# A change to a kernel

A Trainium2 kernel in raw Bass. Each change is traced through the code before it is run; then its result is given, and at the end why.

## The inputs

From the reference program:

~~~python
D_MODEL = 1024
BATCH = 1
SEQ = 256
DEPTH = 1
EPS = 1e-6
GRID_W = 64
D_MIX = D_MODEL
GLA_HEADS = 4
GLA_DK = 64
GLA_DV = 128
GLA_KEY_WIDTH = GLA_HEADS * GLA_DK
GLA_WIDTH = GLA_HEADS * GLA_DV
GLA_GATE_RANK = 16
GLA_GATE_NORM = 16.0
GLA_CHUNK = 64
ATT_HEADS = 8
ATT_KV_HEADS = 2
ATT_HEAD_DIM = 64
ATT_WIDTH = ATT_HEADS * ATT_HEAD_DIM
ATT_KV_WIDTH = ATT_KV_HEADS * ATT_HEAD_DIM
Q_BLOCK = 128
ROPE_THETA = 10000.0
N_GROUPS = 8
EXPERTS_PER_GROUP = 8
N_EXPERTS = N_GROUPS * EXPERTS_PER_GROUP
TOP_K = 2
D_EXPERT = 512
MOE_BLOCK = 128
IN_SIZES = (GLA_KEY_WIDTH, GLA_KEY_WIDTH, GLA_WIDTH, GLA_WIDTH,
            GLA_GATE_RANK, GLA_GATE_RANK,
            ATT_WIDTH, ATT_KV_WIDTH, ATT_KV_WIDTH)
D_IN = 2336
N_MEM = 256
NORM_EPS = 1e-6
NEG_INF = -1e30
MIX_WIDTH = D_MODEL
MOBA_WIDTH = MIX_WIDTH // 2
RET_WIDTH = MIX_WIDTH - MOBA_WIDTH
MOBA_HEAD_DIM = 64
MOBA_HEADS = MOBA_WIDTH // MOBA_HEAD_DIM
MOBA_BLOCK = 256
MOBA_TOPK = 3
MOBA_Q_BLOCK = 32
def setup_inputs(seed=0):
    out = dict(first_inputs(seed))
    for name, value in second_inputs(seed + 1).items():
        if name != "x":
            out[name + "_2"] = value
    return out
def setup_inputs(seed=0):
    import zlib
    import numpy as np
    out = dict(_drawn_inputs(seed))
    spreads = {}
    factors = {'gla_up_fwd_bias': 2.936,
     'gla_out_gain': 3.78,
     'q_norm_gain': 2.859,
     'k_norm_gain': 2.768,
     'b_group': 4.863,
     'b_expert': 5.897,
     'att_out_gain': 4.025,
     'norm2_gain': 2.816}
    for name, (base, spread) in spreads.items():
        noise = np.random.default_rng([zlib.crc32(name.encode()), seed]).standard_normal(out[name].shape)
        drawn = base * np.exp(spread * noise) if base else spread * noise
        out[name] = __import__('jax').numpy.asarray(drawn.astype(out[name].dtype))
    for name, factor in factors.items():
        out[name] = (out[name] * factor).astype(out[name].dtype)
    return out
~~~

## The kernel

This version passes the check below. Parts that the changes do not touch are left out, as marked.

~~~python
from contextlib import ExitStack
import numpy as np
import concourse.bass as bass
from concourse import mybir
F32 = mybir.dt.float32
I32 = mybir.dt.int32
ALU = mybir.AluOpType
ACT = mybir.ActivationFunctionType
AX = mybir.AxisListType
P = 128
SEQ, D = 256, 1024
TT = SEQ // P
KD = D // P
EPS = 1e-6
GLA_H, GLA_DK, GLA_DV, GLA_CHUNK, GLA_RANK = 4, 64, 128, 64, 16
GATE_NORM = 16.0
GQA_H, GQA_KV, HD = 8, 2, 64
NG, EPG, NE, F_EXP = 8, 8, 64, 512
# ... lines 19 to 38 left out
RING, SLOT = 6, 4096
TOK = 32
BATCH = 4
NB = NE // BATCH
MAX_ROUNDS = SEQ // TOK
NEG = -1e30
IN_UNITS = [(C, min(512, D_IN - C)) for C in (1536, 2048, 0, 512, 1024)]
SCRATCH = 5
OUT_G = (6, 7)
# ... lines 48 to 54 stand in the diff
    i = np.arange(P)
    s, t = i[:, None], i[None, :]
    same = (s // GLA_CHUNK) == (t // GLA_CHUNK)
    half = GLA_CHUNK // 2
# ... lines 59 to 62 left out
    cols = {
# ... lines 64 to 68 left out
        "slot": np.tile(np.arange(TOK), (P, 1)),
        "rounds": np.tile(TOK * np.arange(1, MAX_ROUNDS), (P, 1)),
# ... lines 71 to 84 left out
    at, n = {}, 0
    for name, a in cols.items():
        at[name] = (n, n + a.shape[1])
        n += a.shape[1]
    c1 = np.concatenate([np.asarray(a, f) for a in cols.values()], 1)
# ... lines 90 to 111 left out
def build(nc, t_in, consts, out):
    c1_at, c2_at = consts["c1_at"], consts["c2_at"]
    with ExitStack() as ctx:
        def sb(name, cols, dt=F32):
            return ctx.enter_context(nc.sbuf_tensor(name, [P, cols], dt))
        sems, counted = {}, {}
        STAGE_COUNTS = {("n1", "Tv"): 3, ("pm", "tp"): 4, ("n2", "tp"): 3, ("n2", "Ta"): 3, ("n2", "Tv"): 1}
        for signal, stages in (
                ("ss", "n1 mm att n2 fin pm om+pc oc+pf of"),
                ("rstd", "n1 mm gqa att n2 fin pm ret om+pc oc+pf of"),
                ("n", "mix mix2 pc pf"),
                ("tp", "n1 mm mix n2 pm mix2 pc pf"),
                ("Ta", "n1 mm mix n2 pm mix2 pc cmix pf"),
# ... lines 125 to 134 left out
        for signal, counts in (("mm", (10, 4, IN2_MM[6], 4, 9, 9)), ("ev0", (5, 2, IN2_EV[0][6], 2, 3, 3)),
                               ("ev1", (5, 2, IN2_EV[1][6], 2, 6, 6))):
# ... lines 137 to 141 left out
        for signal in ("sc", "nm", "exp", "scaled", "ptp", "PT", "pv"):
            for stage, base in (("gqa", 0), ("moba", 8), ("cross", 14)):
                counted[f"{stage}_{signal}"] = ("attention_" + signal, base, 1)
        for signal, name in (("gs_mm", "sc"), ("gs_tp", "ptp"), ("gs_act", "exp"), ("gs_dve", "PT")):
            counted[signal] = ("attention_" + name, 22, 1)
        for signal, base in (("gu_mm", 0), ("down_mm", 2 * GU_FIRST), ("down_fin", 2 * GU_FIRST + 4)):
            counted[signal] = ("ffn_mm", base, 1)
        for signal, name, base in (("w1_second", "late_in0", 0), ("w1_third", "late_in1", 0),
                                   ("w2_in3", "late_in0", 16), ("w2_in4", "late_in1", 16)):
# ... lines 151 to 180 left out
        for signal in ("moe_g", "moe_gu", "moe_d", "moe_sel"):
            counted[signal] = (signal, 1, 1)
        def S(name):
            name = counted.get(name, (name,))[0]
            if name not in sems:
                sems[name] = ctx.enter_context(nc.semaphore(name))
            return sems[name]
        def at(name, value):
            _, base, stride = counted.get(name, (name, 0, 1))
            return S(name), base + stride * value
        ring = sb("ring", RING * SLOT)
        x = sb("x", TT * D).rearrange("p (t d) -> p t d", t=TT)
        xn = sb("xn", TT * D).rearrange("p (t d) -> p t d", t=TT)
        xT_ = sb("xT", KD * SEQ)
        xT = xT_.rearrange("p (k s) -> p k s", k=KD)
        mix_ = sb("mix", TT * D)
        mix = mix_.rearrange("p (t d) -> p t d", t=TT)
        big = sb("big", 6144)
        aux = sb("aux", 8192)
        c1 = sb("c1", consts["c1"].shape[1])
        c2 = sb("c2", KD * SEQ)
# ... lines 202 to 208 stand in the diff
        def C1(name, lo=0, hi=None):
# ... lines 210 to 214 left out
        ident = C1("ident")
        bank = [ctx.enter_context(nc.psum_tensor(f"bank{i}", [P, 512], F32)) for i in range(8)]
        def kv_of(i4, ch):
            c = 2 * ((ch if i4 < 2 else 3 - ch) // 2) + i4 % 2
# ... lines 219 to 224 stand in the diff
        decay_exp = aux[:, 1024:3072].rearrange("p (i t w c) -> p i t w c", i=4, t=TT, w=2)
# ... lines 226 to 253 left out
        def cut(n):
            cut_at[0] += n
            return big[:, cut_at[0] - n:cut_at[0]]
# ... lines 257 to 268 left out
        picked = cut(2 * NE).rearrange("p (t e) -> p t e", t=TT)
        gate_of = cut(2 * NE).rearrange("p (t e) -> p t e", t=TT)
        place = cut(TT * (NE + BATCH)).rearrange("p (t e) -> p t e", t=TT)
        slots_now = cut(TOK)
        rounds_f = cut(8)
# ... lines 274 to 280 stand in the diff
        ck_rows = big[:, cut_at[0]:cut_at[0] + 2 * D]
        assert cut_at[0] + 2 * D <= 6144
        proj2 = big[:, :].rearrange("p (t c) -> p t c", t=TT)
        xn_flat = xn[:, :, :].rearrange("p t d -> p (t d)")
# ... lines 285 to 288 left out
        CV_COLS = CK_COLS = D // NB
# ... lines 290 to 292 left out
        moe_v = aux[:, 0:2 * D].rearrange("p (t d) -> p t d", t=TT)
        moe_k = aux[:, 6144:8192].rearrange("p (t d) -> p t d", t=TT)
        first_round = gla_gain
        kept_v, kept_k = C1("before"), C1("lower")
# ... lines 297 to 386 left out
        def down_parts(n):
# ... lines 388 to 390 left out
            rows = [down_S[n][:, P * h * i:P * h * (i + 1)].rearrange("p (k s) -> p k s", k=h) for i in range(4)]
# ... lines 392 to 403 left out
        def _(sp):
# ... lines 405 to 407 left out
            for g, (c, n) in enumerate(IN_UNITS):
                src = chunks(t_in["w_in"][0])[:, :, c:c + n]
                dst = slot(g)[:, 0:KD * n].rearrange("p (k c) -> p k c", k=KD)
                if g == 0:
                    for k, signal in enumerate(FIRST_QUARTERS):
                        sp.dma_start(dst[:, 2 * k:2 * k + 2, :], src[:, 2 * k:2 * k + 2, :]).then_inc(S(signal), 16)
# ... lines 414 to 417 left out
            for g in range(RING, PRE_UNITS):
                sp.wait_ge(*at(*slot_read[g - RING]))
# ... lines 420 to 429 stand in the diff
                sp.wait_ge(*at("out_gla", 1))
                sp.dma_start(dst[:, 0:h], w[:, 0:h]).then_inc(S("moe_head"), 16)
                sp.wait_ge(*at("out_mm", TT + 2))
                sp.dma_start(dst[:, h:], w[:, h:]).then_inc(S(f"moe_in{RING - 1}"), 16)
            def last_load(expert):
                w = t_in["w_down"][0, expert].rearrange("e (p k) c -> p (e k) c", p=P)
                dst, h = slot(PRE_UNITS + 2 * RING - 1).rearrange("p (k c) -> p k c", k=4), D // 2
                sp.dma_start(dst[:, :, 0:h], w[:, :, 0:h]).then_inc(S(f"moe_in{RING - 1}"), 16)
# ... lines 438 to 447 stand in the diff
            for u in range(RING):
                if u == RING - 1:
                    split_load(bass.ds(MOE_UNITS[u][1], 1))
                    break
                if PRE_UNITS + u - RING == SCRATCH:
                    sp.wait_ge(*at("gla_o", TT))
# ... lines 454 to 460 stand in the diff
                    sp.wait_ge(*at("rest_mm", 2))
                    sp.wait_ge(*at("gqa_qk", 1))
                    resident(c1[:, dead:dead + D], 7, 1, 0, "ckw_in")
                if PRE_UNITS + u - RING == SCRATCH:
                    sp.wait_ge(*at("mix_n", TT))
                    resident(aux[:, 0:4 * D], 0, 4, D, "cvw_in")
                    resident(aux[:, 7168:8192], 1, 1, 0, "ckw_in")
                    resident(aux[:, 4096:6144], 2, 2, 0, "ckw_in")
                    resident(ck_rows, 4, 2, 0, "ckw_in")
                    sp.wait_ge(*at("out_mm", TT))
                    resident(mix_[:, :], 6, 2, D, "cvw_in")
# ... lines 472 to 493 stand in the diff
                else:
                    last_load(experts_of(NB - 1, u))
            sp.wait_ge(*at("rounds_ready", 1))
# ... lines 497 to 503 stand in the diff
                        else:
                            last_load(experts_of(b, u))
# ... lines 506 to 512 stand in the diff
                if isinstance(src, tuple):
                    for w in range(2):
# ... lines 515 to 524 left out
        def _(pool):
            def load(dst, src, name):
                pool.dma_start(dst, src).then_inc(S(name), 16)
# ... lines 528 to 552 left out
            pool.wait_ge(*at("w1_in0", 16))
            for t in range(TT):
# ... lines 555 to 561 stand in the diff
                pool.tensor_scalar(mem[:, t, :], mem[:, t, :], stat[:, 36 + t:37 + t], None, ALU.mult
                                   ).then_inc(S("mm_n"), 1)
            rstd("gqa", 2 * (GQA_H + GQA_KV), HD, 16, 1)
            pool.wait_ge(*at("mm_tp", TT))
            load(row_gain[:, 1, :], t_in["final_gain"].rearrange("(o d) -> o d", o=1).to_broadcast([P, D]), "finalgain_in")
# ... lines 567 to 578 left out
            pool.tensor_tensor(r8[4], r8[1], rs[5].unsqueeze(2).to_broadcast([P, TT, EPG]), ALU.mult).then_inc(S("pool_chain"), 1)
            pool_chain[0] += 1
            pool.wait_ge(*at("pool_chain", pool_chain[0]))
            pool.tensor_tensor(gate_of.rearrange("p t (g e) -> p t g e", g=NG), rg[2].unsqueeze(3).to_broadcast([P, TT, NG, EPG]),
                               r8[4].unsqueeze(2).to_broadcast([P, TT, NG, EPG]), ALU.mult).then_inc(S("gates"), 1)
# ... lines 584 to 617 left out
        def _(pe):
# ... lines 619 to 909 left out
            def gla_out(t):
# ... lines 911 to 913 left out
                for r in range(2):
# ... lines 915 to 921 left out
                    for di, ch in parts:
                        cc = 64 * (ch % 2)
                        n = ch - 1 if di == 0 else 2 - ch
                        for odd in range(2):
                            o = 64 * odd
                            i = pe.matmul(bank[6 + odd][cc:cc + 64, r * P:(r + 1) * P],
                                          decay_exp[o:o + 64, 2 * di + r, t, 1, cc:cc + 64],
                                          state[o:o + 64, 2 * di + r, n, :], start=False, stop=True,
                                          skip_group_check=True)
# ... lines 931 to 985 left out
            second_rows(1)
# ... lines 987 to 996 stand in the diff
            pe.matmul(bank[5][:, 0:NE], C1("ones"), picked[:, 0, :], start=True, stop=False)
            pe.matmul(bank[7][:, 0:NE], C1("ones"), picked[:, 0, :], start=True, stop=False)
# ... lines 999 to 1004 left out
            pe.matmul(bank[5][:, 0:NE], C1("before"), picked[:, 1, :], start=False, stop=True).then_inc(S("place_mm"), 1)
            pe.matmul(bank[7][:, 0:NE], C1("ones"), picked[:, 1, :], start=False, stop=True).then_inc(S("total_mm"), 1)
# ... lines 1007 to 1009 left out
            for half in range(2):
# ... lines 1011 to 1020 stand in the diff
            with pe.Fori(0, rounds) as c, pe.Fori(0, NB) as b:
                it = c * NB + b
# ... lines 1023 to 1043 stand in the diff
                    if q == 0:
                        pe.wait_ge(*at("cvw_in", 48))
                        pe.wait_ge(*at("moe_v_ev", it + 1))
                    if q == 2:
                        pe.wait_ge(*at("ckw_in", 96))
                    for k in range(KD):
                        i = pe.matmul(bank[4][:, c:c + n], memT[:, k, t * P:(t + 1) * P],
                                      weights[k][:, bass.ds(b * n, n)], start=(k == 0), stop=(k == KD - 1))
                def down(q):
                    arrive("down", q)
                    if q == 1:
                        pe.wait_ge(*at("moe_head", 16))
                    w = slot(PRE_UNITS + MOE_UNITS.index(("down", q))).rearrange("p (k c) -> p k c", k=4)
                    pe.wait_ge(*at("moe_hT", it * BATCH + q + 1))
                    if q >= 2:
                        pe.wait_ge(*at("moe_y_a", it * (2 * BATCH) + 2 * q - 2))
                        pe.wait_ge(*at("moe_y_v", it * (2 * BATCH) + 2 * q - 2))
                    for k in range(4):
                        for m in range(4):
                            i = pe.matmul(bank[6 + q % 2][TOK * m:TOK * (m + 1), 0:SEQ],
                                          hT[:, q % 2, TOK * k:TOK * (k + 1)], w[:, k, SEQ * m:SEQ * (m + 1)],
                                          start=(k == 0), stop=(k == 3), tile_position=(0, TOK * m))
                    i.then_inc(S("moe_d"), 1)
                def down_half(half):
                    q, w = BATCH - 1, slot(PRE_UNITS + 2 * RING - 1).rearrange("p (k c) -> p k c", k=4)
                    if half == 0:
                        arrive("down", q)
                        pe.wait_ge(*at("moe_hT", it * BATCH + q + 1))
                        pe.wait_ge(*at("moe_y_a", it * (2 * BATCH) + 2 * q - 2))
                        pe.wait_ge(*at("moe_y_v", it * (2 * BATCH) + 2 * q - 2))
                    else:
                        pe.wait_ge(*at("moe_y_a", it * (2 * BATCH) + 2 * q))
                        pe.wait_ge(*at("moe_y_v", it * (2 * BATCH) + 2 * q))
# ... lines 1077 to 1083 left out
                    i.then_inc(S("moe_d" if half else "moe_d0"), 1)
                def combine(t, half):
                    pe.wait_ge(*at("moe_y_a", it * (2 * BATCH) + 2 * BATCH - 1 + half))
                    pe.wait_ge(*at("moe_y_v", it * (2 * BATCH) + 2 * BATCH - 1 + half))
                    pe.matmul(bank[2 * t + half][:, :], sel_gateT[:, t * P:(t + 1) * P],
# ... lines 1089 to 1117 stand in the diff
                combine(1, 0)
                combine(0, 1)
# ... lines 1120 to 1133 left out
            for t in range(TT):
                for half in range(2):
                    pe.wait_ge(S("moe_xadd"), rounds * (4 * NB) + 1 + 2 * half + t)
# ... lines 1137 to 1403 left out
            def hidden(j, lo, hi):
                w = post_slot(12 + j // 2).rearrange("p (k w c) -> p k w c", k=KD, w=2)
                for gu in range(2):
                    for k in range(KD):
                        i = pe.matmul(bank[j % 4][:, gu * SEQ + lo:gu * SEQ + hi],
                                      w[:, k, gu, (j % 2) * P:(j % 2 + 1) * P],
                                      xT[:, k, lo:hi], start=(k == 0), stop=(k == KD - 1))
                if hi == SEQ:
                    i.then_inc(S("gu_mm"), 1)
# ... lines 1413 to 1421 left out
            def gate_up_products(i):
                (b11, b12, b21, b22), (t1, t2, t4) = gate_up_parts(i)
                s1, s2, s3, s4 = gs_S
                def block_product(m, left, right, first):
                    for k in range(4):
                        j = pe.matmul(gate_up_bank(i, m), left[:, k, :], right[:, k, :, :], start=(first and k == 0), stop=(k == 3),
                                      skip_group_check=not first)
# ... lines 1429 to 1495 left out
        def _(act):
# ... lines 1497 to 1509 left out
            def evac_T(name, gain=None, dst=xT, tiles=range(TT), b0=(4, 6)):
                for t in tiles:
# ... lines 1512 to 1515 left out
                    else:
                        for k in range(4):
                            i = A(dst[:, k, t * P:(t + 1) * P], src[:, k * P:(k + 1) * P], ACT.Copy,
                                  scale=col_gain[:, gain, k:k + 1])
# ... lines 1520 to 1532 left out
            for t in range(TT):
                act.wait_ge(*at("n1_tp", t + 1))
                for k in range(4):
                    i = A(xT[:, 4 + k, t * P:(t + 1) * P], bank[5 + 2 * t][:, k * P:(k + 1) * P], ACT.Copy,
                          scale=col_gain[:, 0, 4 + k:5 + k])
# ... lines 1538 to 1564 left out
            for di in range(2):
                for ch in range(2):
# ... lines 1567 to 1572 left out
                    A(key_exp[:, i4, :, :].rearrange("p i t c -> p (i t) c")[:, :, o:o + GLA_CHUNK], b[:, :, 0, :], ACT.Exp,
                      scale=-1.0 / GATE_NORM).then_inc(S("sum_exp"), 1)
            for di in range(2):
                act.wait_ge(*at("rest_mm", di + 1))
                A(key_rest[:, di, :, :].rearrange("p t c -> p (t c)"), bank[6 + di][:, :], ACT.Exp,
                  scale=1.0 / GATE_NORM).then_inc(S("rest_exp"), 1)
# ... lines 1579 to 1582 left out
            for r in range(2):
                A(gqa_qT[:, 2 * r:2 * r + 2, :].rearrange("p r s -> p (r s)"), bank[2 + r][:, :], ACT.Copy,
                  scale=HD ** -0.5).then_inc(S("gqa_T"), 1)
# ... lines 1586 to 1625 left out
            def second_evac(half):
                act.wait_ge(*at("n2_tp", 2 + half))
                for k in range(4):
                    i = A(xT[:, 4 * half + k, P:2 * P], bank[6 + half][:, k * P:(k + 1) * P], ACT.Copy,
                          scale=col_gain[:, 5, 4 * half + k:4 * half + k + 1])
                i.then_inc(S("n2_Ta"), 1)
            for t in range(TT):
# ... lines 1633 to 1635 left out
                square("n2", x, 4, xn, t)
                if t == 0:
                    evac_T("n2", 5, tiles=(0,))
# ... lines 1639 to 1659 stand in the diff
            with act.Fori(0, rounds) as c, act.Fori(0, NB) as b:
                it = c * NB + b
                def last_rows(half):
                    act.wait_ge(*at("moe_d" if half else "moe_d0", (it * BATCH + BATCH) if half else it + 1))
                    for m in (0, 2):
                        c0 = 512 * half + P * m
                        i = A(y_batch[TOK * (BATCH - 1):TOK * BATCH, c0:c0 + P],
                              bank[7 - half][TOK * m:TOK * (m + 1), 0:P], ACT.Copy)
# ... lines 1668 to 1698 stand in the diff
                    i = A(xT[:, k, t * P:(t + 1) * P], bank[4 + 2 * t][:, k * P:(k + 1) * P], ACT.Copy,
                          scale=col_gain[:, 1, k:k + 1])
                i.then_inc(S("pm_Ta"), 1)
            for t in range(TT):
                act.wait_ge(S("moe_xadd"), rounds * (4 * NB) + 3 + t)
                square("fin", x, 6, mix, t)
            def evac_even(name, n, dst_of, bank_of, scale=1.0):
                for u in range(n):
                    act.wait_ge(*at(f"{name}_mm", 2 * u + 1))
                    A(dst_of(u), bank_of(u), ACT.Copy, scale=scale).then_inc(S(f"{name}_ev0"), 1)
# ... lines 1709 to 1711 left out
            def in2_first(u):
# ... lines 1713 to 1716 left out
                A(proj2[:, 1, c:c + SEQ], in2_bank[u][0][:, 0:SEQ], ACT.Copy, scale=r[1]).then_inc(S("in2_ev0"), 1)
            def in2_second(u):
                c, r = IN2_UNITS[u], [in2_scale[:, t:t + 1] for t in range(TT)]
                act.wait_ge(*at("in2_mm", IN2_MM[u] + 3))
                A(proj2[:, 0, c:c + SEQ], in2_bank[u][0][:, 0:SEQ], ACT.Copy, scale=r[0]).then_inc(S("in2_ev0"), 1)
            def in2_evac(u):
# ... lines 1723 to 1725 left out
                A(proj2[:, 0, IN2_UNITS[u]:IN2_UNITS[u] + 512], bank[0][:, :], ACT.Copy, scale=in2_scale[:, 0:1]).then_inc(S("in2_ev0"), 1)
# ... lines 1727 to 1745 left out
            for r in range(2):
                act.wait_ge(*at("m_tp", r + 1))
                A(two_chunks(m_qT, r), bank[2 + r][:, :], ACT.Copy, scale=HD ** -0.5).then_inc(S("m_T"), 1)
# ... lines 1749 to 1763 left out
            def gate(t):
# ... lines 1765 to 1776 left out
            def y_half(name, t):
                for u in range(2):
                    act.wait_ge(*at(f"{name}_mm", 2 * u + t + 1 if name == "down" else 2 * t + u + 1))
# ... lines 1780 to 1873 left out
        def _(dve):
# ... lines 1875 to 2103 left out
            V.memset(stat[:, 120:121], 0.0).then_inc(S("moe_xadd"), 4)
            V.memset(stat[:, 122:123], 0.0).then_inc(S("moe_g"), 1)
            V.memset(stat[:, 125:126], 0.0).then_inc(S("moe_gu"), 1)
            V.memset(stat[:, 123:124], 0.0).then_inc(S("moe_d"), 1)
            V.memset(stat[:, 124:125], 0.0).then_inc(S("moe_v_ev"), 1)
            V.memset(stat[:, 126:127], 0.0).then_inc(S("moe_half"), 16 * (NB - 1))
            V.memset(first_round, 2.0)
            V.tensor_scalar(slots_now, C1("slot"), -float(TOK), None, ALU.add).then_inc(S("moe_round"), 1)
# ... lines 2112 to 2115 left out
            def pick(t, between=None):
# ... lines 2117 to 2137 left out
                V.scalar_tensor_tensor(picked[:, t, :].rearrange("p (g e) -> p g e", g=NG),
                                       r8[3][:, t, :].unsqueeze(1).to_broadcast([P, NG, EPG]), 1.5,
                                       group.unsqueeze(2).to_broadcast([P, NG, EPG]), ALU.is_lt, ALU.mult).then_inc(S("picked"), 1)
# ... lines 2141 to 2159 left out
            link(V.tensor_reduce(rs[2][0:1, 0:1], bank[7][0:1, 0:NE], AX.X, ALU.max))
            link(V.tensor_scalar(rounds_f[0:1, 0:7], C1("rounds")[0:1, :], rs[2][0:1, 0:1], 1.0, ALU.is_lt, ALU.add,
                                 accum_out=rounds_f[0:1, 7:8]))
            V.tensor_copy(rounds_i[0:1, 0:1], rounds_f[0:1, 7:8]).then_inc(S("rounds_ready"), 1)
            V.tensor_tensor(rg[0], lg, over(rs[0], NG), ALU.subtract).then_inc(S("route_d"), 1)
# ... lines 2165 to 2174 stand in the diff
            dve.wait_ge(*at("route_e", 2))
# ... lines 2176 to 2178 left out
            V.reciprocal(rs[5], rs[5]).then_inc(S("gate_sum"), 1)
# ... lines 2180 to 2187 stand in the diff
                dve.wait_ge(*at("moe_round", c + 2))
                V.tensor_scalar(first_round, first_round, -1.0, 0.0, ALU.add, ALU.max)
                with dve.Fori(0, NB) as b:
# ... lines 2191 to 2198 left out
                    i.then_inc(S("moe_selg"), 1)
                    dve.wait_ge(*at("moe_xg_mm", it * 2 + 2))
                    dve.wait_ge(*at("moe_selg", it + 1))
                    select(bass.ds(b * BATCH + BATCH, BATCH))
                    def last_rows(half):
                        dve.wait_ge(*at("moe_d" if half else "moe_d0", (it * BATCH + BATCH) if half else it + 1))
                        for m in (1, 3):
                            c0 = 512 * half + P * m
                            i = V.tensor_copy(y_batch[TOK * (BATCH - 1):TOK * BATCH, c0:c0 + P],
                                              bank[7 - half][TOK * m:TOK * (m + 1), 0:P])
                        i.then_inc(S("moe_y_v"), 1)
                    def add(n):
                        half, t = n // 2, n % 2
# ... lines 2212 to 2237 stand in the diff
                        add(n)
            def evac_odd(name, n, dst_of, bank_of, scale=None):
                for u in range(n):
                    dve.wait_ge(*at(f"{name}_mm", 2 * u + 2))
                    if scale is None:
# ... lines 2243 to 2248 left out
            for t in range(TT):
                dve.wait_ge(*at("pm_tp", 2 * t + 2))
                V.tensor_tensor(xT[:, 4:8, t * P:(t + 1) * P], bank[5 + 2 * t][:, :].rearrange("p (k s) -> p k s", k=4),
                                col_gain[:, 1, 4:8].unsqueeze(2).to_broadcast([P, 4, P]), ALU.mult).then_inc(S("pm_Tv"), 1)
            dve.wait_ge(*at("moe_xadd", rounds * (4 * NB) + 4))
# ... lines 2254 to 2682 left out
def kernel(**inputs):
# ... lines 2684 to 2686 left out
    arrays, t_in = {}, {}
# ... lines 2688 to 2691 left out
        t_in[name] = dram(f"in_{name}_dram", np.ascontiguousarray(inputs[name]))
    c1, c1_at, c2, c2_at, mask = shape_constants()
# ... lines 2694 to 2699 left out
~~~

## The check

Each version is built for the chip and then run in the instruction-level simulator with its race detector on. The run must end, and the outputs must be finite and agree with the reference within bounds. A version can fail by a data race, a semaphore race, a deadlock, NaN or inf, wrong values, a read of memory that it has not written, or a refusal by the build. The simulator fills memory that was never written with NaN and refuses most reads of bytes that still belong to an earlier tile. The race detector takes semaphore waits and drains, with what follows from them, as order. Queue order serves between TensorE's matmuls and transposes, except in the row-tile case below; on another engine it does not order a compute instruction's write after an earlier compute instruction's read, whatever the distance. It also counts as data races, when nothing orders them, two engines on one PSUM bank and 32-partition quadrant, reads included; two matmuls from different row tiles of one tiling mode into one bank and quadrant; and two Pool instructions in which different Q7 cores both read or both write the same 16 partitions, the cores being counted from each operand's start partition. A wait on an engine's compute instruction covers its earlier compute instructions. Most reads of SBUF or PSUM bytes last written under another tensor's name are refused, padding included.

## Change 1, to the kernel above

~~~diff
--- before.py
+++ after.py
@@ -48,7 +48,9 @@
 PRE_UNITS = 8
 FAR = 4096.0
 GQA_PAIRS = [(0, 2), (1, 3), (4, 6), (5, 7)]
-MOE_UNITS = [(part, q) for q in range(BATCH) for part in ("gate", "up", "down")]
+MOE_UNITS = [(part, 2 * h + r) for h in range(BATCH // 2) for part in ("gate", "up", "down") for r in range(2)]
+HALF = P // 2
+KH = 16
 assert len(MOE_UNITS) == 2 * RING
 def shape_constants():
     f = np.float32
@@ -202,7 +204,7 @@
         gla_mask = aux[:, 7680:8192].bitcast(I32)
         row_gain = sb("row_gain", 2 * D).rearrange("p (r d) -> p r d", r=2)
         col_gain = sb("col_gain", 7 * KD).rearrange("p (r k) -> p r k", r=7)
-        moe_gain = sb("moe_gain", KD)[:, :]
+        moe_gain = sb("moe_gain", KH)[:, :]
         att_col = sb("att_col", 4)[:, :]
         stat = sb("stat", 128)
         rounds_i = sb("rounds_i", 1, I32)
@@ -219,6 +221,9 @@
             return bank[6 + ch % 2][:, c * P:(c + 1) * P]
         def slot(g):
             return ring[:, (g % RING) * SLOT:(g % RING + 1) * SLOT]
+        def two_slots(u):
+            g = (PRE_UNITS + u) % RING
+            return ring[:, g * SLOT:(g + 2) * SLOT]
         proj = big[:, 0:TT * D_IN].rearrange("p (t c) -> p t c", t=TT)
         smallw = aux[:, 0:1024]
         la = aux[:, 0:1024].rearrange("p (t c) -> p t c", t=TT)
@@ -274,7 +279,7 @@
         sel = cut(2 * P).rearrange("p (t s) -> p t s", t=TT)
         sel_gate = cut(2 * P).rearrange("p (t s) -> p t s", t=TT)
         sel_gateT = cut(2 * P)
-        xg = cut(KD * P).rearrange("p (k s) -> p k s", k=KD)
+        xg = cut(KH * HALF).rearrange("p (k s) -> p k s", k=KH)
         eg = cut(2 * P).rearrange("p (i c) -> p i c", i=2)
         hx = cut(2 * P).rearrange("p (i j f) -> p i j f", i=2, j=4)
         hT = cut(2 * P).rearrange("p (i c) -> p i c", i=2)
@@ -420,10 +425,22 @@
                 u = OUT_G.index(g)
                 sp.dma_start(slot(g).rearrange("p (k c) -> p k c", k=KD), chunks(t_in["w_out"][0])[:, :, 512 * u:512 * (u + 1)]
                              ).then_inc(S(f"w1_in{g % RING}"), 16)
+            def pair_rows(part, experts):
+                return t_in["w_" + part][0, experts].rearrange("e (p k) c -> (e p) (k c)", p=HALF)
+            def loads(us):
+                return [u for u in us if MOE_UNITS[u][0] == "down" or MOE_UNITS[u][1] % 2 == 0]
             def moe_load(u, expert):
                 part, _ = MOE_UNITS[u]
-                w = t_in["w_" + part][0, expert].rearrange("e (p k) c -> p (e k c)", p=P)
-                sp.dma_start(slot(PRE_UNITS + u), w).then_inc(S(f"moe_in{u % RING}"), 16)
+                if part == "down":
+                    sp.dma_start(slot(PRE_UNITS + u), t_in["w_down"][0, expert].rearrange("e (p k) c -> p (e k c)", p=P)
+                                 ).then_inc(S(f"moe_in{u % RING}"), 16)
+                else:
+                    sp.dma_start(two_slots(u), pair_rows(part, expert)).then_inc(S(f"moe_in{u % RING}"), 16)
+            def first_half_load(u):
+                part, q = MOE_UNITS[u]
+                k0 = q % 2 * SLOT
+                sp.dma_start(slot(PRE_UNITS + u), pair_rows(part, bass.ds(0, 2))[:, k0:k0 + SLOT]
+                             ).then_inc(S(f"moe_in{u - 1 if q % 2 else u + 1}"), 16)
             def split_load(expert):
                 w = t_in["w_down"][0, expert].rearrange("e (p k) c -> p (e k c)", p=P)
                 dst, h = slot(PRE_UNITS + RING - 1), SLOT // 2
@@ -438,10 +455,12 @@
                 sp.dma_start(dst[:, :, h:], w[:, :, h:]).then_inc(S("moe_half"), 16)
             def moe_slot_free(u, done):
                 part, q = MOE_UNITS[u - RING]
+                if part != "down":
+                    q += 1
                 n = done + q + 1 if u >= RING else done - BATCH + q + 1
                 sp.wait_ge(*at({"gate": "moe_g", "up": "moe_gu", "down": "moe_d"}[part], n))
             def experts_of(b, u):
-                return bass.ds(b * BATCH + MOE_UNITS[u][1], 1)
+                return bass.ds(b * BATCH + MOE_UNITS[u][1], 1 if MOE_UNITS[u][0] == "down" else 2)
             rows = chunks(t_in["w_ckv_2"][0])
             def resident(dst, k, n, c, signal):
                 sp.dma_start(dst.rearrange("p (k c) -> p k c", k=n), rows[:, k:k + n, c:c + D]).then_inc(S(signal), 16)
@@ -454,7 +473,10 @@
                     sp.wait_ge(*at("gqa_pv", len(GQA_PAIRS) * TT))
                 else:
                     sp.wait_ge(*at(*slot_read[PRE_UNITS + u - RING]))
-                moe_load(u, bass.ds(MOE_UNITS[u][1], 1))
+                if MOE_UNITS[u][0] == "down":
+                    moe_load(u, bass.ds(MOE_UNITS[u][1], 1))
+                else:
+                    first_half_load(u)
                 if u == 1:
                     sp.wait_ge(*at("mm_tp", TT))
                     resident(row_gain[:, 0, :], 6, 1, 0, "ckw_in")
@@ -472,22 +494,21 @@
             sp.wait_ge(*at("route_mm", TT))
             resident(xT_[:, :], 4, 2, D, "cvw_in")
             resident(aux[:, 6144:7168], 0, 1, 0, "ckw_in")
-            part, q = MOE_UNITS[RING]
-            w = t_in["w_" + part][0, bass.ds(q, 1)].rearrange("e (p k) c -> p (e k c)", p=P)
-            dst, h = slot(PRE_UNITS + RING), SLOT // 2
+            w, dst = pair_rows(MOE_UNITS[RING][0], bass.ds(MOE_UNITS[RING][1], 2)), two_slots(RING)
             for n in range(2):
                 sp.wait_ge(*at("moe_g0", n + 1))
-                sp.dma_start(dst[:, n * h // 2:(n + 1) * h // 2], w[:, n * h // 2:(n + 1) * h // 2]).then_inc(S("moe_next"), 16)
-            sp.wait_ge(*at("moe_g", 1))
-            sp.dma_start(dst[:, h:], w[:, h:]).then_inc(S(f"moe_in{RING % RING}"), 16)
+                sp.dma_start(dst[:, n * SLOT // 2:(n + 1) * SLOT // 2], w[:, n * SLOT // 2:(n + 1) * SLOT // 2]
+                             ).then_inc(S("moe_next"), 16)
+            sp.wait_ge(*at("moe_g", 2))
+            sp.dma_start(dst[:, SLOT:], w[:, SLOT:]).then_inc(S(f"moe_in{RING % RING}"), 16)
             with sp.Fori(0, NB - 1) as b:
-                for u in range(RING + 1, 2 * RING):
+                for u in loads(range(RING + 2, 2 * RING)):
                     moe_slot_free(u, b * BATCH)
                     moe_load(u, experts_of(b, u))
-                for u in range(RING + 1):
+                for u in loads(range(RING + 1)):
                     moe_slot_free(u, b * BATCH + BATCH)
                     moe_load(u, experts_of(b + 1, u))
-            for u in range(RING + 1, 2 * RING):
+            for u in loads(range(RING + 2, 2 * RING)):
                 moe_slot_free(u, (NB - 1) * BATCH)
                 if u < 2 * RING - 1:
                     moe_load(u, experts_of(NB - 1, u))
@@ -497,7 +518,7 @@
             rounds = sp.value_load(rounds_i[0:1, 0:1], min_val=1, max_val=MAX_ROUNDS)
             with sp.If(rounds > 1):
                 with sp.Fori(1, rounds) as c, sp.Fori(0, NB) as b:
-                    for u in range(2 * RING):
+                    for u in loads(range(2 * RING)):
                         moe_slot_free(u, c * NE + b * BATCH)
                         if u < 2 * RING - 1:
                             moe_load(u, experts_of(b, u))
@@ -506,7 +527,7 @@
             for u, (src, view, signal, value) in enumerate(post):
                 if u < POST_RING:
                     part, q = MOE_UNITS[RING + (POST_SLOTS[u] - G2) % RING]
-                    sp.wait_ge(S("moe_d" if part == "down" else "moe_gu"), rounds * NE + (q + 2 - BATCH))
+                    sp.wait_ge(S("moe_d" if part == "down" else "moe_gu"), rounds * NE + ((q if part == "down" else q | 1) + 2 - BATCH))
                 else:
                     sp.wait_ge(*at(post[u - POST_RING][2], post[u - POST_RING][3]))
                 dst = view(post_slot(u))
@@ -555,7 +576,8 @@
                 load(mem[:, t, :], mem_rows[:, t, :], f"mem_in{t}")
             load(gla_mask, consts["mask"], "mask_in")
             load(gla_gain, t_in["gla_out_gain"][0:1, :].to_broadcast([P, GLA_DV]), "glagain_in")
-            load(moe_gain, t_in["norm2_gain"][0].rearrange("(p k) -> p k", p=P), "moegain_in")
+            for r in range(2):
+                load(moe_gain[HALF * r:HALF * r + HALF, :], t_in["norm2_gain"][0].rearrange("(p k) -> p k", p=HALF), "moegain_in")
             for t in range(TT):
                 rstd_tile("mm", t, 36)
                 pool.wait_ge(*at("mm_rstd", t + 1))
@@ -987,10 +1009,14 @@
             route(1, range(0, 4))
             keep_warm(2, 2)
             route(1, range(4, KD))
+            def pair_slots(t, r):
+                return sel[:, t, :].rearrange("p (h r j) -> p r h j", h=2, r=2)[:, r]
             def first_gather(t, half):
-                for k in range(4 * half, 4 * half + 4):
-                    i = pe.matmul(bank[2 + half][:, (k % 4) * P:(k % 4 + 1) * P], xn[:, t, k * P:(k + 1) * P], sel[:, t, :],
-                                  start=(t == 0 and k % 4 == 0), stop=(t == TT - 1), skip_group_check=True)
+                for k in range(8 * half, 8 * half + 8):
+                    for r in range(2):
+                        i = pe.matmul(bank[2 + half][HALF * r:HALF * r + HALF, (k % 8) * HALF:(k % 8 + 1) * HALF],
+                                      xn[:, t, k * HALF:(k + 1) * HALF], pair_slots(t, r),
+                                      start=(t == 0 and k % 8 == 0), stop=(t == TT - 1), skip_group_check=True)
                 return i
             pe.wait_ge(*at("picked", 1))
             pe.matmul(bank[4][:, 0:NE], C1("before"), picked[:, 0, :], start=True, stop=True).then_inc(S("place_mm"), 1)
@@ -1011,10 +1037,11 @@
                 first_gather(1, half).then_inc(S("moe_xg_mm"), 1)
             def gather(it, half):
                 pe.wait_ge(*at("moe_sel", it + 1))
-                for k in range(4 * half, 4 * half + 4):
+                for k in range(8 * half, 8 * half + 8):
                     for t in range(TT):
-                        i = pe.matmul(bank[2 + half][:, (k % 4) * P:(k % 4 + 1) * P], xn[:, t, k * P:(k + 1) * P],
-                                      sel[:, t, :], start=(t == 0), stop=(t == TT - 1))
+                        for r in range(2):
+                            i = pe.matmul(bank[2 + half][HALF * r:HALF * r + HALF, (k % 8) * HALF:(k % 8 + 1) * HALF],
+                                          xn[:, t, k * HALF:(k + 1) * HALF], pair_slots(t, r), start=(t == 0), stop=(t == TT - 1))
                 i.then_inc(S("moe_xg_mm"), 1)
             pe.wait_ge(*at("rounds_ready", 1))
             rounds = pe.value_load(rounds_i[0:1, 0:1], min_val=1, max_val=MAX_ROUNDS)
@@ -1023,21 +1050,26 @@
                 def arrive(part, q):
                     u = MOE_UNITS.index((part, q))
                     pe.wait_ge(*at(f"moe_in{u % RING}", it * 32 + 16 * (u // RING + 1)))
-                def hidden(part, q, dst, signal):
-                    arrive(part, q)
-                    if MOE_UNITS[RING] == (part, q):
+                def hidden(part, h, dst, signal):
+                    arrive(part, 2 * h)
+                    if h == 0:
+                        pe.wait_ge(*at("moe_in1" if part == "gate" else "moe_in3", 16))
+                    elif part == "gate":
                         pe.wait_ge(*at("moe_next", 32))
-                    w = slot(PRE_UNITS + MOE_UNITS.index((part, q))).rearrange("p (k c) -> p k c", k=KD)
-                    for k in range(KD):
-                        if (part, q) == ("gate", 0) and k in (2, 4):
+                    w = two_slots(MOE_UNITS.index((part, 2 * h))).rearrange("p (k c) -> p k c", k=KH)
+                    for k in range(KH):
+                        if (part, h) == ("gate", 0) and k in (4, 8):
                             i.then_inc(S("moe_g0"), 1)
-                        if (part, q, k) == ("gate", 0, 4):
+                        if (part, h, k) == ("gate", 0, 8):
                             pe.wait_ge(*at("moe_xg_v", it + 1))
                         for j in range(4):
-                            i = pe.matmul(dst[TOK * j:TOK * (j + 1), 0:P], xg[:, k, TOK * q:TOK * (q + 1)],
-                                          w[:, k, j * P:(j + 1) * P], start=(k == 0), stop=(k == KD - 1),
-                                          tile_position=(0, TOK * j))
-                    i.then_inc(S(signal), 1)
+                            for r in range(2):
+                                o = HALF * r
+                                i = pe.matmul(dst[r][TOK * j:TOK * (j + 1), 0:P], xg[o:o + HALF, k, TOK * h:TOK * (h + 1)],
+                                              w[o:o + HALF, k, j * P:(j + 1) * P], start=(k == 0), stop=(k == KH - 1),
+                                              tile_position=(o, TOK * j))
+                                if (k, j) == (KH - 1, 3):
+                                    i.then_inc(S(signal), 1)
                 def memory_rows(q):
                     t, keys = q % 2, q // 2
                     weights, n, c = (ck_weights, CK_COLS, P + t * CK_COLS) if keys else (cv_weights, CV_COLS, t * CV_COLS)
@@ -1089,29 +1121,28 @@
                               y_batch[:, half * 512:(half + 1) * 512], start=True, stop=True
                               ).then_inc(S("moe_cmb"), 1)
                 pe.wait_ge(*at("moe_xg_a", it + 1))
-                for q in range(BATCH):
-                    if q < 2:
-                        pe.wait_ge(*at("moe_xadd", it * 4 + 1 + 2 * q))
-                    hidden("gate", q, bank[q % 2], "moe_g")
-                    if q == 0:
-                        pe.wait_ge(*at("moe_selg", it + 1))
-                        for t in range(TT):
-                            i = pe.transpose(bank[5][:, t * P:(t + 1) * P], sel_gate[:, t, :], ident)
-                        i.then_inc(S("moe_selT_tp"), 1)
-                        pe.wait_ge(*at("moe_selT", it + 1))
-                    if q == 2:
-                        memory_rows(2)
-                    if q == 3:
-                        pe.wait_ge(*at("moe_xadd", it * 4 + 4))
-                        gather(it + 1, 0)
-                        gather(it + 1, 1)
-                    hidden("up", q, bank[5], "moe_gu")
-                    if q < 2:
-                        memory_rows(q)
-                    if q == 2:
-                        memory_rows(3)
-                    if q < BATCH - 1:
-                        down(q)
+                pe.wait_ge(*at("moe_xadd", it * 4 + 3))
+                hidden("gate", 0, (bank[0], bank[1]), "moe_g")
+                pe.wait_ge(*at("moe_selg", it + 1))
+                for t in range(TT):
+                    i = pe.transpose(bank[5][:, t * P:(t + 1) * P], sel_gate[:, t, :], ident)
+                i.then_inc(S("moe_selT_tp"), 1)
+                pe.wait_ge(*at("moe_selT", it + 1))
+                hidden("up", 0, (bank[5], bank[7]), "moe_gu")
+                memory_rows(0)
+                memory_rows(1)
+                down(0)
+                down(1)
+                memory_rows(2)
+                memory_rows(3)
+                pe.wait_ge(*at("moe_xadd", it * 4 + 4))
+                gather(it + 1, 0)
+                gather(it + 1, 1)
+                hidden("gate", 1, (bank[0], bank[1]), "moe_g")
+                pe.wait_ge(*at("moe_y_a", it * (2 * BATCH) + 4))
+                pe.wait_ge(*at("moe_y_v", it * (2 * BATCH) + 4))
+                hidden("up", 1, (bank[5], bank[7]), "moe_gu")
+                down(2)
                 down_half(0)
                 down_half(1)
                 combine(0, 0)
@@ -1639,21 +1670,21 @@
                 else:
                     second_evac(1)
                 act.wait_ge(*at("n2_rstd", t + 1))
-                A(xn[:, t, :].rearrange("p (k q) -> p q k", k=KD), x[:, t, :].rearrange("p (q k) -> p q k", k=KD), ACT.Copy,
+                A(xn[:, t, :].rearrange("p (k q) -> p q k", k=KH), x[:, t, :].rearrange("p (q k) -> p q k", k=KH), ACT.Copy,
                   scale=stat[:, 4 + t:5 + t]).then_inc(S("n2_n"), 1)
             act.wait_ge(*at("route_d", 1))
             A(rg[1], rg[0], ACT.Exp).then_inc(S("route_e"), 1)
             act.wait_ge(*at("route_d", 2))
             A(r8[4], r8[2], ACT.Exp).then_inc(S("route_e"), 1)
-            act.wait_ge(*at("moegain_in", 16))
+            act.wait_ge(*at("moegain_in", 32))
             def gathered(it):
                 act.wait_ge(*at("moe_xg_mm", it * 2 + 1))
-                for k in range(4):
-                    i = A(xg[:, k, :], bank[2][:, k * P:(k + 1) * P], ACT.Copy, scale=moe_gain[:, k:k + 1])
+                for k in range(KD):
+                    i = A(xg[:, k, :], bank[2][:, k * HALF:(k + 1) * HALF], ACT.Copy, scale=moe_gain[:, k:k + 1])
                 i.then_inc(S("moe_xg_a"), 1)
             act.wait_ge(*at("moe_xg_mm", 2))
-            for k in range(4, KD):
-                i = A(xg[:, k, :], bank[3][:, (k - 4) * P:(k - 3) * P], ACT.Copy, scale=moe_gain[:, k:k + 1])
+            for k in range(KD, KH):
+                i = A(xg[:, k, :], bank[3][:, (k - KD) * HALF:(k - KD + 1) * HALF], ACT.Copy, scale=moe_gain[:, k:k + 1])
             i.then_inc(S("moe_xg_v"), 1)
             act.wait_ge(*at("rounds_ready", 1))
             rounds = act.value_load(rounds_i[0:1, 0:1], min_val=1, max_val=MAX_ROUNDS)
@@ -1668,31 +1699,35 @@
                     i.then_inc(S("moe_y_a"), 1)
                 act.wait_ge(*at("moe_selT_tp", it + 1))
                 A(sel_gateT, bank[5][:, 0:SEQ], ACT.Copy).then_inc(S("moe_selT"), 1)
-                for q in range(BATCH):
-                    rows_at = bass.ds(b * CV_COLS, CV_COLS)
-                    homes = [(moe_v[:, :, rows_at], kept_v), (moe_k[:, :, rows_at], kept_k)]
-                    homes = [(home, kept.rearrange("p (t c) -> p t c", t=TT)) for home, kept in homes]
-                    if q == 2:
-                        act.wait_ge(*at("cvw_in", 48))
-                        act.wait_ge(*at("ckw_in", 96))
-                        for home, kept in homes:
-                            A(kept, home, ACT.Copy)
+                rows_at = bass.ds(b * CV_COLS, CV_COLS)
+                homes = [(moe_v[:, :, rows_at], kept_v), (moe_k[:, :, rows_at], kept_k)]
+                homes = [(home, kept.rearrange("p (t c) -> p t c", t=TT)) for home, kept in homes]
+                def silu(q):
                     act.wait_ge(*at("moe_g", it * BATCH + q + 1))
                     A(eg[:, q % 2, :], bank[q % 2][:, 0:P], ACT.Silu).then_inc(S("moe_e"), 1)
-                    if q == BATCH - 1:
-                        act.wait_ge(*at("moe_gu", it * BATCH + BATCH))
-                        gathered(it + 1)
-                    if q == BATCH - 1:
-                        last_rows(0)
-                        for home, kept in homes:
-                            i = A(home, kept, ACT.Copy)
-                        i.then_inc(S("moe_v_ev"), 1)
-                        last_rows(1)
-                        continue
+                def rows(q):
                     act.wait_ge(*at("moe_d", it * BATCH + q + 1))
                     for m in (0, 2):
                         A(y_batch[TOK * q:TOK * (q + 1), SEQ * m:SEQ * (m + 1)],
                           bank[6 + q % 2][TOK * m:TOK * (m + 1), 0:SEQ], ACT.Copy).then_inc(S("moe_y_a"), 1)
+                silu(0)
+                silu(1)
+                rows(0)
+                rows(1)
+                act.wait_ge(*at("cvw_in", 48))
+                act.wait_ge(*at("ckw_in", 96))
+                for home, kept in homes:
+                    A(kept, home, ACT.Copy)
+                silu(2)
+                silu(3)
+                act.wait_ge(*at("moe_gu", it * BATCH + BATCH))
+                gathered(it + 1)
+                rows(2)
+                last_rows(0)
+                for home, kept in homes:
+                    i = A(home, kept, ACT.Copy)
+                i.then_inc(S("moe_v_ev"), 1)
+                last_rows(1)
             for t in range(TT):
                 act.wait_ge(*at("pm_tp", 2 * t + 1))
                 for k in range(4):
@@ -2165,10 +2200,10 @@
             V.tensor_scalar(r8[5], r8[3], 1.5, None, ALU.is_lt)
             link(V.tensor_reduce(rs[1], r8[0], AX.X, ALU.max))
             V.tensor_tensor(r8[2], r8[0], over(rs[1], EPG), ALU.subtract).then_inc(S("route_d"), 1)
-            dve.wait_ge(*at("moegain_in", 16))
+            dve.wait_ge(*at("moegain_in", 32))
             dve.wait_ge(*at("moe_xg_mm", 1))
-            V.tensor_tensor(xg[:, 0:4, :], bank[2][:, :].rearrange("p (k s) -> p k s", k=4),
-                            moe_gain[:, 0:4].unsqueeze(2).to_broadcast([P, 4, P]), ALU.mult).then_inc(S("moe_xg_a"), 1)
+            V.tensor_tensor(xg[:, 0:KD, :], bank[2][:, :].rearrange("p (k s) -> p k s", k=KD),
+                            moe_gain[:, 0:KD].unsqueeze(2).to_broadcast([P, KD, HALF]), ALU.mult).then_inc(S("moe_xg_a"), 1)
             V.tensor_scalar(place[:, :, NE:], place[:, :, 0:BATCH], -float(TOK), None, ALU.add)
             dve.wait_ge(*at("route_e", 1))
             V.tensor_reduce(rs[3], rg[1], AX.X, ALU.add)
@@ -2180,8 +2215,8 @@
             rounds = dve.value_load(rounds_i[0:1, 0:1], min_val=1, max_val=MAX_ROUNDS)
             def gathered(it):
                 dve.wait_ge(*at("moe_xg_mm", it * 2 + 2))
-                V.tensor_tensor(xg[:, 4:8, :], bank[3][:, :].rearrange("p (k s) -> p k s", k=4),
-                                moe_gain[:, 4:8].unsqueeze(2).to_broadcast([P, 4, P]), ALU.mult).then_inc(S("moe_xg_v"), 1)
+                V.tensor_tensor(xg[:, KD:KH, :], bank[3][:, :].rearrange("p (k s) -> p k s", k=KD),
+                                moe_gain[:, KD:KH].unsqueeze(2).to_broadcast([P, KD, HALF]), ALU.mult).then_inc(S("moe_xg_v"), 1)
             dve.wait_ge(*at("gates", 1))
             with dve.Fori(0, rounds) as c:
                 V.tensor_scalar(slots_now, slots_now, float(TOK), None, ALU.add).then_inc(S("moe_round"), 1)
@@ -2212,26 +2247,31 @@
                         xs = x[:, t, half * 512:(half + 1) * 512]
                         dve.wait_ge(*at("moe_cmb", it * 4 + n + 1))
                         V.tensor_tensor(xs, xs, bank[2 * t + half][:, :], ALU.add).then_inc(S("moe_xadd"), 1)
-                    for q in range(BATCH):
+                    def gated(q):
                         dve.wait_ge(*at("moe_e", it * BATCH + q + 1))
                         dve.wait_ge(*at("moe_gu", it * BATCH + q + 1))
                         V.tensor_tensor(hx[:, q % 2, :, :].rearrange("p j f -> p f j"),
                                         eg[:, q % 2, :].rearrange("p (f j) -> p f j", j=4),
-                                        bank[5][:, 0:P].rearrange("p (f j) -> p f j", j=4),
+                                        bank[5 + 2 * (q % 2)][:, 0:P].rearrange("p (f j) -> p f j", j=4),
                                         ALU.mult).then_inc(S("moe_h"), 1)
                         dve.wait_ge(*at("moe_h", it * BATCH + q + 1))
                         V.transpose(hT[:, q % 2, :], hx[:, q % 2, :, :].rearrange("p j f -> p (j f)")
                                     ).then_inc(S("moe_hT"), 1)
-                        if q == BATCH - 1:
-                            gathered(it + 1)
-                            break
+                    def rows(q):
                         dve.wait_ge(*at("moe_d", it * BATCH + q + 1))
                         for m in (1, 3):
                             V.tensor_copy(y_batch[TOK * q:TOK * (q + 1), SEQ * m:SEQ * (m + 1)],
                                           bank[6 + q % 2][TOK * m:TOK * (m + 1), 0:SEQ]).then_inc(S("moe_y_v"), 1)
-                        if q == 2:
-                            for n, kept in enumerate((kept_v, kept_k)):
-                                V.copy_predicated(kept, first_round.bitcast(I32), bank[4][:, n * P:(n + 1) * P])
+                    gated(0)
+                    gated(1)
+                    rows(0)
+                    rows(1)
+                    gated(2)
+                    gated(3)
+                    gathered(it + 1)
+                    rows(2)
+                    for n, kept in enumerate((kept_v, kept_k)):
+                        V.copy_predicated(kept, first_round.bitcast(I32), bank[4][:, n * P:(n + 1) * P])
                     last_rows(0)
                     last_rows(1)
                     for n in range(4):
~~~

### Trace

1. Hunks in order.
   - `MOE_UNITS` becomes gate0, gate1, up0, up1, down0, down1, gate2, gate3, up2, up3, down2, down3. `HALF` is 64 and `KH` is 16.
   - `moe_gain` gets 16 columns and is loaded by two DMAs. `xg` becomes 16 x 64.
   - `two_slots`, `pair_rows`, `loads` and `first_half_load` give pair loads and change who increments `moe_in0..3`.
   - `moe_slot_free`, the SP loops and the post wait are adapted.
   - The gathers use 64-column outputs. `hidden` uses two row tiles into banks (0,1) and (5,7).
   - The PE, ACT and DVE loop bodies are unrolled in a new order: pair 0, rows, pair 1, last rows.
   - The `xn` permutation and the `moe_gain` evacuation use `KH`.

2. Slots. `two_slots(0)` has g = 8 % 6 = 2, so slots 2,3. u=2 gives 4,5; u=6 gives 2,3; u=8 gives 4,5. The downs u=4,5,10,11 sit in slots 0,1,0,1. No pair wraps past slot 5. A pair row is 16*512 = 8192 columns, two slots of 4096.

3. Layout. The weights put row d = 16p+k at partition 64e+p, block k. `xn` is written as `"p (q k)"` with k=16, so position 64k+q holds d = 16q+k, and the gain has the same split. `xg` partition 64r+p holds experts 2h+r at columns 32h, by `pair_slots`. `hidden` reads `xg[o:o+HALF, k, TOK*h:...]`, so the values match. `xg` keeps 1024 columns.

4. Arrival counts. `first_half_load(0)` raises `moe_in1` and u=1 raises `moe_in0`; u=2 and u=3 raise `moe_in3` and `moe_in2`. `hidden("gate", 0)` at it=0 waits `moe_in0` >= 16 and `moe_in1` >= 16, so both halves are in. Gate h=1 waits `moe_in0` >= 32 and `moe_next` >= 32, covering the three part loads. At it=1, `moe_in0` must be 48, reached by the full load of u=0. `moe_in4` and `moe_in5` get 32 per batch, down3 included. `moegain_in` is 32 from two DMAs and both waiters ask for 32. Whether that name has an alias stands in left-out lines.

5. Slot release. For u=8, unit 2 is up0, q becomes 1, and the wait is `moe_gu` done+2. For u=0, unit 6 is gate2, q becomes 3, giving n = done. For u=6, the wait is `moe_g` done+2, the first pair of the next batch. u=4 waits for down2 and u=5 for down3. The partial load waits `moe_g0` after k=0..3 (2048 columns), then after k=4..7, then `moe_g` 2. The SP order of 8,10,11, then 0,2,4,5,6 follows the PE order, so no cycle appears. In the last batch the post wait gives q|1 = 3 for gate and up, which is 1 + rounds*NE - 4 + 4. That agrees.

6. Gather flags. In `first_gather`, the start at k%8==0 for r=0 clears two quadrants and for r=1 the other two; later k find clear bits. The Trainium skill's PSUM page states that the zero region is the bank times the written quadrants. In `gather`, each k finishes t=1 before the next start clears the bits, so sums are kept. Both r use all 128 rows, so there is no row tile clash.

7. Row tiles in `hidden`. r=0 goes to bank 0 or 5, r=1 to bank 1 or 7; no bank takes both. Full-row writers meet bank 7 in `down(1)`, which waits `moe_hT` 2, after `gated(1)` has read it. `up` h=1 waits `moe_y_a` and `moe_y_v` at 8*it+4, after both `rows(1)`. The next batch's `up` 0 follows the combines, which waited for 8*it+7 and so for `last_rows(0)` on bank 7. Bank 5 transposes are closed by `moe_selT`.

8. Banks 0 and 1. Gate 0 waits `moe_xadd` it*4+3. With the seed of 4, that covers adds n=0 (bank 0) and n=2 (bank 1). Gate h=1 comes after `moe_hT` 2, which needs both SiLUs. `moe_g` rises once for r=0, then once for r=1; `silu(0)` reads bank 0 only.

9. Double buffers. `gated(2)` overwrites `hx[0]` after `moe_gu` 3, which PE reaches after `down(0)`, and that waited `moe_hT` 1. `silu(2)` overwrites `eg[0]` after `moe_g` 3, also later. The `xg` rewrites by ACT and DVE both wait `moe_gu` 4, after the last read.

10. `kept_v` and `kept_k`. ACT copies home to kept after `rows(1)`. DVE then runs `V.copy_predicated(kept, first_round.bitcast(I32), bank[4]...)`, and ACT copies kept to home after `last_rows(0)`. The first pair is ordered: DVE's `rows(2)` waits `moe_d` 3, PE's `down(2)` needed `moe_hT` 3, and that needed ACT's `silu(2)`, issued after the copies. Bank 4 is complete too, since `memory_rows` precede `down(2)`.

11. Is the second pair ordered, DVE's write of kept before ACT's read?
   - Before the change, DVE did `copy_predicated` at q==2, then the product and transpose of q=3. `down_half(0)` waits `moe_hT` 4, raises `moe_d0`, and ACT's `last_rows(0)` waits for it. That chain carried the order.
   - Now DVE does `gated(2)`, `gated(3)`, `gathered(it + 1)`, `rows(2)`, then `copy_predicated`. `moe_hT` 4 is raised before the predicated copy.
   - For it=0: PE runs `down(2)`; `down_half(0)` waits `moe_hT` 4 and `moe_y_a`, `moe_y_v` at 4, all met before DVE's `rows(2)`, and raises `moe_d0`. ACT does `rows(2)` on `moe_d` 3, `last_rows(0)` on `moe_d0`, then `A(home, kept, ACT.Copy)`.
   - DVE's `copy_predicated` carries no increment. The next DVE increment is `moe_y_v` from `last_rows(0)`, and no printed ACT wait names `moe_y_v`. PE's wait on it for combine comes too late for ACT's home copy.

12. Could another wait close it? ACT's `gathered` waits `moe_xg_mm` from PE, raised before gate h=1. `down_half(1)` waits `moe_y_v` 6, which ends at `rows(2)`, still before the predicated copy, and ACT's home copies precede `last_rows(1)` anyway. The body lines of `down_half` are left out, but lie outside the edited hunks. Both copies touch the same `C1("before")` and `C1("lower")` bytes, a write on DVE against a read on ACT.

13. Forecast. The arithmetic, slots, arrival counts and bank use close. The moved `copy_predicated` loses the only order before ACT's read of kept, on every trip from it=0. A race detector that works from waits should flag it whatever the timing; if timing also slips, memory rows would be wrong later. The first failure expected is a data race on SBUF.

Verdict before the run: it fails with a data race (chance of passing: 6 in 100).

### Result

The version failed with a data race.

~~~text
RaceCondition: Single-core race (core 0)
READ(c1) without proper synchronization with prior op WRITE(c1) which is DVE instruction #203, but this READ is only synchronized with DVE instructions through #199.
Prior Instruction I-4459 : DVE CopyPredicated out=[dt.float32@c1_set+160:[[1615, 128], [1, 128]]] in=[dt.int32@gla_gain_set:[[128, 128], [1, 128]], dt.float32@bank4_set:[[512, 128], [1, 128]]] 
Current Instruction I-3653 : ACT Activation out=[dt.float32@aux_set:R[Activation_tmp_3615][[8192, 128], [1024, 2], [1, 64]]] in=[dt.float32@c1_set+160:[[1615, 128], [1, 128]], 0, 1, 0] func=ActivationFunctionType.Copy 
~~~

## Trying a fix

Step 11 found it. DVE #203 is the first `V.copy_predicated`; counting back past two row copies and `gathered`, #199 is the `moe_hT` 4 transpose. ACT's refused read, `c1_set+160`, is the home copy. The repair places the copies before that transpose, between `gated(2)` and `gated(3)`.

~~~diff
--- before.py
+++ after.py
@@ -2268,9 +2268,9 @@
                     rows(1)
                     gated(2)
+                    for n, kept in enumerate((kept_v, kept_k)):
+                        V.copy_predicated(kept, first_round.bitcast(I32), bank[4][:, n * P:(n + 1) * P])
                     gated(3)
                     gathered(it + 1)
                     rows(2)
-                    for n, kept in enumerate((kept_v, kept_k)):
-                        V.copy_predicated(kept, first_round.bitcast(I32), bank[4][:, n * P:(n + 1) * P])
                     last_rows(0)
                     last_rows(1)
~~~

`gated(2)` waits `moe_e` 3, after ACT's copies into kept, and `moe_gu` 3, after all `memory_rows`, so the predicated copies find both inputs ready. `moe_hT` 4, `moe_d0` and ACT's `last_rows(0)` then order them before the home copies. No count or space changes. The remaining risk is a second fault in the new row tiles or later trips, hidden behind this one; the printed waits there appear to close. Chance of passing: 85 in 100.

The patched version passed the check.

The run confirms the cure for the check: the race is gone in the simulator, and the patched version was not run on a chip. The patch adds no wait; the predicated copies come back under `moe_hT` 4, as before the change. It gives up one overlap: `down_half(0)` now waits behind those copies too. The feared second fault in row tiles or later trips did not appear.

## Why change 1 failed

The rule that decides the case is the check's: only semaphore waits and drains, with what follows from them, order a write on DVE before a read on ACT. A compute instruction without an increment is published by a later increment on a compute instruction or an explicit drain of its engine, if the reader's chain of waits includes that one.

Before the change, the predicated copy stood at `q == 2`, ahead of the transpose of `q` 3, so `moe_hT` 4 covered it.

The Trainium skill's overview says that engines run in parallel and synchronize only through semaphores, so a chip could copy home the rows before DVE wrote the memory results (not run).

The trace in hindsight. Step 11 decided it, and step 12 rightly closed the other waits. The patched version changes only the place of the predicated copies, so its pass bears out, for the check, the row tiles of step 7, the slots, the arrival counts (32, then 48 for `moe_in0`) and the release counts. Step 4 left the alias of `moegain_in` open and step 12 the body of `down_half`; the pass settles both for the check only.

To carry over. When a loop body is unrolled and reordered, take each compute instruction without an increment, find the later increment on its engine that used to publish it, and check that this increment, or another one on a compute instruction or an explicit drain of that engine, still comes after the instruction and is one that the other engine's chain of waits needs before it touches the same bytes.
